# A change to a kernel

A Trainium2 kernel in raw Bass. Each change is traced through the code before it is run; then its result is given, and at the end why.

## The inputs

From the reference program:

~~~python
D_MODEL = 2048
BATCH = 1
SEQ = 256
DEPTH = 1
MIX_WIDTH = D_MODEL
GROUP_WIDTH = MIX_WIDTH // 4
HEAD_DIM = 128
N_HEADS_PER_MIXER = GROUP_WIDTH // HEAD_DIM
CHUNK = 128
SHORT_CONV = 3
CONFORMER_CONV = 31
POOL_WINDOWS = (2, 4, 8, 16)
POOL_GROUP = GROUP_WIDTH // len(POOL_WINDOWS)
D_FF = ((8 * D_MODEL // 3 + 255) // 256) * 256
PLE_DIM = 256
EPS = 1e-6
A_COLS = 2 * GROUP_WIDTH
B_COLS = 3 * GROUP_WIDTH
C_COLS = 2 * GROUP_WIDTH
D_COLS = GROUP_WIDTH
IN_COLS = A_COLS + B_COLS + C_COLS + D_COLS
N_MIXERS = 4
N_SWA = (DEPTH + 3) // N_MIXERS
N_RWKV = (DEPTH + 2) // N_MIXERS
N_MLSTM = (DEPTH + 1) // N_MIXERS
N_FOX = DEPTH // N_MIXERS
SWA_HEAD_DIM = 64
SWA_HEADS = D_MODEL // SWA_HEAD_DIM
SWA_KV_HEADS = SWA_HEADS // 8
SWA_GROUP = SWA_HEADS // SWA_KV_HEADS
SWA_WIDTH = SWA_HEADS * SWA_HEAD_DIM
SWA_KV_WIDTH = SWA_KV_HEADS * SWA_HEAD_DIM
SWA_IN = 2 * SWA_WIDTH + 2 * SWA_KV_WIDTH
SWA_WINDOW = 128
SWA_BLOCK = 128
REL_BUCKETS = 32
RWKV_N_MIX = 6
def setup_inputs(seed=0):
    out = dict(first_inputs(seed))
    for name, value in second_inputs(seed + 1).items():
        if name != "x":
            out[name + "_2"] = value
    return out
def setup_inputs(seed=0):
    import zlib
    import numpy as np
    out = dict(_drawn_inputs(seed))
    spreads = {}
    factors = {'sgu_ln_g': 5.931,
     'sgu_ln_b': 8.0,
     'sgu_b': 4.144,
     'cf_conv_b': 4.358,
     'cf_ln_g': 3.477,
     'cf_ln_b': 8.0,
     'norm_ple_g': 7.846,
     'rel_bias_2': 2.821,
     'swa_norm_2': 4.48,
     'swa_q_gain_2': 8.0,
     'swa_k_gain_2': 8.0,
     'swa_sinks_2': 32.509}
    for name, (base, spread) in spreads.items():
        noise = np.random.default_rng([zlib.crc32(name.encode()), seed]).standard_normal(out[name].shape)
        drawn = base * np.exp(spread * noise) if base else spread * noise
        out[name] = __import__('jax').numpy.asarray(drawn.astype(out[name].dtype))
    for name, factor in factors.items():
        out[name] = (out[name] * factor).astype(out[name].dtype)
    return out
~~~

## The kernel

This version passes the check below. Parts that the changes do not touch are left out, as marked.

~~~python
import numpy as np
from contextlib import ExitStack
import concourse.bass as bass
import concourse.mybir as mybir
F32 = mybir.dt.float32
F32R = mybir.dt.float32r
ALU = mybir.AluOpType
ACT = mybir.ActivationFunctionType
AX = mybir.AxisListType.X
P = 128
D = 2048
S = 256
T = S // P
CW = 512
NG = D // CW
KT = D // P
CK = 2
EPS = 1e-6
RAW = 8
SPL = 4
TAPS = 31
WINDOWS = (2, 4, 8, 16)
HD = 64
HG = 8
MASKED = -1e30
IN_ORDER = (6, 5, 2, 4, 3, 7, 1, 0)
U_G, U_A, U_H, U_CG, U_BG, U_D, U_V, U_U = range(8)
OUT_ROWS = (4, 6, 12, 14, 0, 2, 8, 10)
SWA_ORDER = (4, 0, 1, 2, 3, 5, 6, 7, 8)
UNITS = [(8, e) for e in "adadaaaa"]
UNITS += [(1, "a")] * 4
UNITS += [(8, "d")] * 4
FFN_UNIT = len(UNITS)
# ... lines 34 to 37 left out
PLE_UNIT = len(UNITS)
UNITS += [(8, "a")] * 4
SWA_UNIT = len(UNITS)
UNITS += [(8, "a")] * 9
SO_UNIT = len(UNITS)
UNITS += [(8, "d")] * 4
START = [sum(n for n, _ in UNITS[:u]) for u in range(len(UNITS) + 1)]
PROJ_UNIT, OUT_UNIT = 8, 12
HALVES = "d" + "xx" * 4 + "d" + "dx" + "aa" + "aa" + "dd" + "aa" + "xx" + "dd" + "aa" + "xx"
H_MIX, H_X, H_VEC, H_INIT, H_HC, H_SC, H_BG, H_PZ, H_PO, H_CB, H_CN, H_OA = 0, 1, 9, 10, 12, 14, 16, 18, 20, 22, 24, 26
H_FFN = len(HALVES)
HALVES += "xx" * 4
H_HID = len(HALVES)
HALVES += "xx" * 11
H_PLE = len(HALVES)
HALVES += "xx" * 4
H_SWA = len(HALVES)
HALVES += "xx" * 4
H_K = len(HALVES)
HALVES += "aa"
H_Q, H_PT, H_PV, H_OG = {}, {}, {}, {}
# ... lines 59 to 76 left out
ROUNDS = ((0, 0, 8, 1), (1, 0, 4, 2), (1, 4, 4, 2))
BUSY = (35, 40, 47, 56, 57, 60, 61, 62, 63)
class Lap:
    def __init__(self, oct=0, a=0, d=0, h=0):
        self.oct, self.a, self.d, self.h = oct, a, d, h
    @classmethod
    def at(cls, r, j=0):
        return cls(12 * r + 2 * j, 4 * r + j, 8 * r + j, 8 * r + 2 * j)
ONCE = Lap()
# ... lines 86 to 98 left out
def pool_counts():
    return np.array([[min(t + 1, w) for w in WINDOWS for t in range(16)]], np.float32)
def build(nc, x, p, norm_mix_g, w_in, sgu_ln_g, sgu_ln_b, sgu_w, sgu_b, sc_conv_w, cf_conv_w,
# ... lines 102 to 104 left out
    def rows(w):
        return w.rearrange("l (k p) n -> p (l k) n", p=P)
# ... lines 107 to 110 left out
    with ExitStack() as ctx:
        def sb(name, shape, dt=F32):
            return ctx.enter_context(nc.sbuf_tensor(name, shape, dt))
        def bank(name):
            return ctx.enter_context(nc.psum_tensor(name, [P, 512], F32))
        def sem(name):
            return ctx.enter_context(nc.semaphore(name))
# ... lines 118 to 120 left out
        yh, yl = sb("yh", [P, KT, S], F32R), sb("yl", [P, KT, S], F32R)
        hh, hl = sb("hh", [P, KT, S], F32R), sb("hl", [P, KT, S], F32R)
        resid = sb("resid", [P, T, D])
        wide = sb("wide", [P, T, D])
        big = sb("big", [P, D])
        tile = [sb(f"tile{i}", [P, 1024]) for i in range(8)]
        def tok(i):
            return tile[i][:].rearrange("p (t n) -> p t n", t=T)
        def feat(i):
            return tile[i][:].rearrange("p (k n) -> p k n", k=4)
        conv_term = wide[:, 0, 3 * CW:4 * CW].rearrange("p (i n) -> p i n", i=2)
        ident = sb("ident", [P, P])
        flip = sb("flip", [P, P])
        vec = sb("vec", [P, 114])
        cw = sb("cw", [P, TAPS * 4])
        gfs = sb("gfs", [P, KT])
        gqk = sb("gqk", [P, 1])
        sinks = sb("sinks", [P, 32])
        rcount = sb("rcount", [P, 4, 16])
        first16 = sb("first16", [P, 4, 16])
        minus_half = sb("minus_half", [P, 16])
        ssq = sb("ssq", [P, 4, T, NG])
        ssq_x1 = sb("ssq_x1", [P, T])
        ms = sb("ms", [P, 12, 16])
        eps_ms = sb("eps_ms", [P, 12, 16])
# ... lines 146 to 156 left out
        V_MIX, V_FFN, V_PLE, V_FIN, V_SWA = 0, 16, 32, 48, 64
        V_CB, V_LG, V_LB, V_SC, V_PS, V_SB, V_Q, V_K = 80, 84, 88, 92, 104, 108, 112, 113
        R_X, R_SGU, R_CONF, R_FFN, R_PLE, R_FIN, R_SWA, R_K, R_Q = range(9)
        acc = [[bank(f"acc{i}{t}") for t in range(T)] for i in range(2)]
        tp = [bank(f"tp{i}") for i in range(2)]
        sp = [bank(f"sp{i}") for i in range(2)]
        x_in = [sem(f"x_in{c}") for c in range(8)]
        mix_in = sem("mix_in")
# ... lines 165 to 175 left out
        feat_hi = sem("feat_hi")
        consts = sem("consts")
        masked = sem("masked")
        prod = sem("prod")
# ... lines 180 to 184 left out
        conv = sem("conv")
        conv_terms = sem("conv_terms")
        conv_pool = sem("conv_pool")
        mix_hi = sem("mix_hi")
        mix_ready = sem("mix_ready")
        bias_psum = sem("bias_psum")
        bias_sb = sem("bias_sb")
        sgu_ready = sem("sgu_ready")
        sgu_sum = sem("sgu_sum")
        oa_ready = sem("oa_ready")
        pooled = sem("pooled")
        x1_ready = sem("x1_ready")
        kv_flipped = sem("kv_flipped")
        kv_ready = sem("kv_ready")
        kd_ready = sem("kd_ready")
        q_squares = sem("q_squares")
        scores = sem("scores")
        scored = sem("scored")
        smax = sem("smax")
        expd = sem("expd")
        og_ready = sem("og_ready")
        last_bank = sem("last_bank")
        last_sums = sem("last_sums")
        stored = sem("stored")
        def wait_left(eng, u, lap=ONCE):
            e = UNITS[u][1]
            n = sum(1 for _, o in UNITS[:u + 1] if o == e)
            eng.wait_ge(left[e], n + (lap.a if e == "a" else lap.d))
        def wait_unit(eng, u, lap=ONCE):
            eng.wait_ge(used, START[u + 1] + 8 * lap.oct)
        def taker(h):
            return "a" if HALVES[h] == "a" else "d"
        def wait_half_left(eng, h, lap=ONCE):
            n = sum(1 for i in range(h + 1) if taker(i) == taker(h))
            eng.wait_ge(tp_left[taker(h)], n + (lap.h if taker(h) == "d" else 0))
        def wait_half(eng, h, lap=ONCE):
            eng.wait_ge(tp_ready, h + 1 + lap.h)
        def hi_count(h):
            return sum(1 for i in range(h + 1) if HALVES[i] == "x")
        def bank_of(h):
            return (sp if h in (H_X + 2, H_X + 3, H_X + 6, H_X + 7) else tp)[h % 2]
        def before(h):
            if h in (H_MIX, H_X, H_X + 2, H_X + 3):
                return None
            return h - 4 if H_X + 4 <= h <= H_X + 9 else h - 2
        def half_tile(h):
            return bank_of(h)[:].rearrange("p (k n) -> p k n", k=2)
# ... lines 232 to 234 left out
        small_loads += [
            (tile[0][V_FIN:V_FIN + KT, 0:P], final_norm_g.rearrange("(k p) -> k p", p=P)),
            (tile[0][V_SC:V_SC + 12, 0:P], sc_conv_w.rearrange("l k (c p) -> (l k c) p", p=P)),
            (tile[0][V_SB:V_SB + 4, 0:P], sgu_b.rearrange("l h t -> (l h) t")),
            (tile[0][V_Q:V_Q + 1, 0:HD], swa_q_gain), (tile[0][V_Q:V_Q + 1, HD:P], swa_q_gain),
            (tile[0][V_K:V_K + 1, 0:HD], swa_k_gain), (tile[0][V_K:V_K + 1, HD:P], swa_k_gain),
            (tile[1][0:TAPS * 4, 0:P], cf_conv_w.rearrange("l k (c p) -> (l k c) p", p=P)),
# ... lines 242 to 252 left out
        def conv_operands(lag, f):
            col = 4 * (TAPS - 1 - lag) + f
            return feat(0)[:, f, 0:S - lag], cw[:, col:col + 1], vec[:, V_CB + f:V_CB + f + 1]
        block = ctx.enter_context(nc.Block())
        @block.sync
        def _(sp_):
            def load(s, view, k, col, lap=ONCE):
                if s >= RAW:
                    sp_.wait_ge(lo_ready, s - RAW + 1 + 8 * lap.oct)
                sp_.dma_start(w_raw[:, s % RAW], view[:, bass.ds(k, CK), bass.ds(col, CW)]).then_inc(
                    raw_in[s % RAW], 16)
            for c in range(8):
                cols = slice(S * c, S * (c + 1))
                sp_.dma_start(resid[:, :, cols], x_v[:, :, cols]).then_inc(x_in[c], 16)
                load(c, win_v, CK * c, CW * IN_ORDER[0])
            for dst, src in small_loads:
                sp_.dma_start(dst, src).then_inc(params_in, 16)
            for u in range(1, 8):
                for c in range(8):
                    load(START[u] + c, win_v, CK * c, CW * IN_ORDER[u])
            for j in range(NG):
                load(START[PROJ_UNIT + j], wpp_v, 0, CW * j)
            for j in range(NG):
                for c in range(8):
                    load(START[OUT_UNIT + j] + c, wout_v, OUT_ROWS[c], CW * j)
            def load_pair(s, col, lap=ONCE):
                for c in range(8):
                    load(s + c, wg_v, CK * c, col, lap)
                for c in range(8):
                    load(s + 8 + c, wu_v, CK * c, col, lap)
            load_pair(START[FFN_UNIT], 0)
            with sp_.Fori(0, 2) as r:
                with sp_.Fori(0, 3) as j:
                    load_pair(START[FFN_UNIT + 2], (r * 4 + j) * CW + CW, Lap.at(r, j))
                for d in range(4):
                    for c in range(8):
                        load(START[FFN_UNIT + 8 + d] + c, wd_v, r * KT + CK * c, CW * d, Lap.at(r))
                load_pair(START[FFN_UNIT + 12], r * (4 * CW) + 4 * CW, Lap.at(r))
            base = FFN_UNIT + 26
            with sp_.Fori(0, 2) as j:
                load_pair(START[base], j * CW + 9 * CW, Lap(oct=2 * j))
            for d in range(4):
                for c in range(6):
                    load(START[base + 4 + d] + c, wd_v, 2 * KT + CK * c, CW * d)
            for j in range(NG):
                for c in range(8):
                    load(START[PLE_UNIT + j] + c, wpg_v, CK * c, CW * j)
            for j, col in enumerate(SWA_ORDER):
                for c in range(8):
                    load(START[SWA_UNIT + j] + c, swi_v, CK * c, CW * col)
            for j in range(NG):
                for c in range(8):
                    load(START[SO_UNIT + j] + c, swo_v, CK * c, CW * j)
            for j in range(NG - 1):
                wait_left(sp_, SO_UNIT + j)
                sp_.dma_start(out_v[:, :, CW * j:CW * (j + 1)], resid[:, :, CW * j:CW * (j + 1)]).then_inc(stored, 16)
            for t in range(T):
                sp_.wait_ge(last_sums, t + 1)
                sp_.dma_start(out_v[:, t, 3 * CW:], resid[:, t, 3 * CW:]).then_inc(stored, 16)
            sp_.wait_ge(stored, 16 * (NG - 1 + T))
        @block.gpsimd
        def _(pool):
            pool.memset(ident[:], 0.0).then_inc(consts, 1)
            pool.memset(flip[:], 0.0).then_inc(consts, 1)
            pool.memset(minus_half[:], -0.5).then_inc(consts, 1)
            pool.wait_ge(consts, 3)
            pool.memset(tile[4][32:33, 896:928], 1.0).then_inc(consts, 1)
            pool.wait_ge(consts, 4)
            pool.affine_select(out=ident[:], in_=ident[:], compare_op=ALU.not_equal, fill=1.0, base=0,
                               pattern=[[-1, P]], channel_multiplier=1).then_inc(consts, 1)
            pool.affine_select(out=flip[:], in_=flip[:], compare_op=ALU.not_equal, fill=1.0, base=1 - P,
                               pattern=[[1, P]], channel_multiplier=1).then_inc(consts, 1)
            pool.wait_ge(x_in[3], 16)
            for dst, src in other_loads:
                pool.dma_start(dst, src).then_inc(late_in, 16)
            pool.wait_ge(late_in, 16 * len(other_loads))
            causal = tile[6][:, 0:512].rearrange("p (h n) -> p h n", h=4)
            pool.affine_select(out=causal, in_=causal, compare_op=ALU.is_ge, fill=0.0, base=0,
                               pattern=[[0, 4], [-1, P]], channel_multiplier=1).then_inc(masked, 1)
            def rsqrt(k, src, n, scale):
                pool.wait_ge(want, k + 1)
                pool.tensor_scalar(eps_ms[:, k, 0:n], src, scale, EPS, ALU.mult, ALU.add).then_inc(eps_done, 1)
                pool.wait_ge(eps_done, k + 1)
                pool.tensor_tensor(rs[:, k, 0:n], eps_ms[:, k, 0:n], minus_half[:, 0:n], ALU.pow).then_inc(got, 1)
            rsqrt(R_X, ms[:, R_X, 0:T], T, 1.0 / D)
            pool.wait_ge(bias_sb, 1)
            pool.dma_start(bias_rows, tile[4][0:32, 512:896]).then_inc(bias_out, 16)
            wait_half_left(pool, H_HC + 1)
            for lag in range(TAPS):
                dst, (src, w_, bias) = feat(1)[:, 3, lag:S], conv_operands(lag, 3)
                if lag == 0:
                    pool.tensor_scalar(dst, src, w_, bias, ALU.mult, ALU.add).then_inc(conv_pool, 1)
                    continue
                term = conv_term[:, lag % 2, 0:S - lag]
                pool.tensor_scalar(term, src, w_, None, ALU.mult).then_inc(conv_terms, 1)
                pool.wait_ge(conv_terms, lag)
                pool.wait_ge(conv_pool, lag)
                pool.tensor_tensor(dst, dst, term, ALU.add).then_inc(conv_pool, 1)
            rsqrt(R_SGU, mv[:, :, 1], 8, 1.0)
            rsqrt(R_CONF, cmv[:, :, 1], T, 1.0)
            pool.wait_ge(sgu_ready, 1)
            pool.dma_start(big[:, :], final_norm_g.rearrange("(l n) -> l n", l=1).partition_broadcast(P)).then_inc(bias_in, 16)
            for k in (R_FFN, R_PLE, R_FIN):
                rsqrt(k, ms[:, k, 0:T], T, 1.0 / D)
            rsqrt(R_SWA, ssq_x1[:], T, 1.0 / D)
            def load_bias(g):
                src = bass.AP(bias_rows.tensor, g * HG * 3 * P, [[1, P], [3 * P, HG], [1, 2 * P]])
                pool.dma_start(big[:].rearrange("p (h n) -> p h n", h=HG), src).then_inc(bias_in, 16)
            pool.wait_ge(x1_ready, 1)
            pool.wait_ge(bias_out, 16)
            load_bias(0)
            rsqrt(R_K, ms[:, R_K, 0:8], 8, 1.0 / HD)
            for g in range(4):
                wait_left(pool, SWA_UNIT + 1 + g)
                pool.tensor_tensor(tile[5][:], tile[1][:], tile[1][:], ALU.mult).then_inc(q_squares, 1)
                if g:
                    pool.wait_ge(scored, 3 * g)
                    load_bias(g)
                rsqrt(R_Q + g, ms[:, R_Q + g, :], 16, 1.0 / HD)
        @block.scalar
        def _(act):
            def split(s, lap=ONCE):
                act.wait_ge(raw_in[s % RAW], 16 * (s // RAW + 1) + 16 * lap.oct)
                if s >= SPL:
                    act.wait_ge(used, s - SPL + 1 + 8 * lap.oct)
                act.activation(w_hi[:, s % SPL], w_raw[:, s % RAW], ACT.Copy).then_inc(hi_ready, 1)
            def take(u, dst, func, scale, lap=ONCE):
                wait_unit(act, u, lap)
                for t in range(T):
                    s_ = scale if isinstance(scale, float) else scale[:, t:t + 1]
                    last = act.activation(dst[:, t], acc[u % 2][t][:], func, scale=s_)
                last.then_inc(left["a"], 1)
            def high(h, dst, gains=None, lap=ONCE, halves=2):
                for i in range(halves):
                    wait_half(act, h + i, lap)
                    if gains is None:
                        last = act.activation(dst[:, 2 * i:2 * i + 2], half_tile(h + i), ACT.Copy)
                    else:
                        for k in range(2):
                            last = act.activation(dst[:, 2 * i + k], half_tile(h + i)[:, k], ACT.Copy,
                                                  scale=gains[:, 2 * i + k:2 * i + k + 1])
                    last.then_inc(feat_hi, 1)
            def copy(h, dst, scale=1.0):
                for i in range(2):
                    wait_half(act, h + i)
                    act.activation(dst[:, 512 * i:512 * (i + 1)], tp[(h + i) % 2][:], ACT.Copy,
                                   scale=scale).then_inc(tp_left["a"], 1)
            def square(row, j, junk=6):
                if row or j:
                    act.wait_ge(squares, 8 * row + 2 * j)
                for t in range(T):
                    act.activation(tok(junk)[:, t], resid[:, t, CW * j:CW * (j + 1)], ACT.Square,
                                   accum_out=ssq[:, row, t, j:j + 1]).then_inc(squares, 1)
            rx = rs[:, R_X]
            act.dma_start(tile[0][V_MIX:V_MIX + KT, 0:P], norm_mix_g.rearrange("l (k p) -> (l k) p", p=P)).then_inc(mix_in, 16)
            act.wait_ge(consts, 3)
            act.activation(rden[:, 11, :], minus_half[:, 0:8], ACT.Copy)
            for u in range(8):
                for c in range(8):
                    s = START[u] + c
                    if s == 0:
                        wait_half_left(act, H_MIX)
                        high(H_X, yh[:, 0:2], vec[:, V_MIX:V_MIX + 2], halves=1)
                    split(s)
                    if u == 0 and c:
                        high(H_X + c, yh[:, 2 * c:2 * c + 2], vec[:, V_MIX + 2 * c:V_MIX + 2 * c + 2], halves=1)
                    if u == 0 and c >= 4:
                        square(0, c - 4, junk=2)
# ... lines 421 to 423 left out
                    if (u, c) == (1, 5):
                        wait_half(act, H_INIT + 1)
                        act.activation(hh[:, 12:14], half_tile(H_INIT + 1), ACT.Copy).then_inc(feat_hi, 1)
                        act.wait_ge(bias_psum, 1)
                        act.activation(tile[4][0:32, 512:896], sp[0][0:32, 0:384], ACT.Copy).then_inc(bias_sb, 1)
                    if (u, c) == (2, 7):
                        copy(H_HC, tile[0])
                    if (u, c) == (3, 3):
                        wait_left(act, U_A)
                        take(U_H, tok(2), ACT.Copy, rx)
                    if (u, c) == (4, 7):
                        act.wait_ge(bias_out, 16)
                        copy(H_SC, tile[4])
                    if (u, c) == (5, 3):
                        take(U_BG, tok(2), ACT.Copy, rx)
                    if (u, c) == (6, 1):
                        wait_half_left(act, H_BG + 1)
                        act.activation(hh[:, 0:4], feat(5), ACT.Copy).then_inc(mix_hi, 1)
                    if (u, c) == (6, 3):
                        take(U_D, tok(3), ACT.Copy, rx)
                    if (u, c) == (6, 7):
                        copy(H_PZ, tile[4])
# ... lines 446 to 454 left out
            for j in range(NG):
                for c in range(8):
# ... lines 457 to 459 left out
                    if (j, c) == (0, 1):
# ... lines 461 to 469 left out
                        wait_half_left(act, H_CN + 1)
                        act.activation(hh[:, 12:16], feat(6), ACT.Copy).then_inc(mix_hi, 1)
                    if (j, c) == (0, 3):
                        high(H_OA, hh[:, 8:12])
# ... lines 474 to 508 left out
            with act.Fori(0, 2) as j:
                lap = Lap(2 * j, j, j, 2 * j)
                for c in range(16):
# ... lines 512 to 514 left out
                    if c == 11:
                        wait_left(act, base - 1, lap)
                        take(base, tok(0), ACT.Silu, rf, lap)
            for d in range(4):
                for c in range(6):
# ... lines 520 to 522 left out
                    if d and c == 4:
                        wait_left(act, base + 4 + d - 1)
                        square(2, d - 1)
                    if d and c == 5:
# ... lines 527 to 547 left out
            def exp(g, r):
                n = 3 * g + r
                _, h0, nh, nk = ROUNDS[r]
                act.wait_ge(smax, n + 1)
                sv = tile[(2, 6)[n % 2]][:].rearrange("p (h n) -> p h n", h=nh)
                for i in range(nh):
                    act.activation(sv[:, i], sv[:, i], ACT.Exp, bias=negm[:, n, i:i + 1],
                                   accum_out=ssum[:, n, i:i + 1])
                act.activation(ssink[:, n, 0:nh], ssink[:, n, 0:nh], ACT.Exp).then_inc(expd, 1)
            for v in range(9):
                for c in range(8):
                    split(START[SWA_UNIT + v] + c)
                    if (v, c) == (0, 3):
                        act.wait_ge(x1_ready, 3)
                        take(PLE_UNIT + 3, tok(0), ACT.Sigmoid, rp)
                    if (v, c) == (0, 4):
                        act.wait_ge(x1_ready, 4)
                        square(3, 3)
                    if (v, c) == (0, 5):
                        high(H_SWA + 6, hh[:, 12:16], gfs[:, 12:16])
                    if (v, c) in ((0, 7), (1, 0)):
                        t = v
                        act.wait_ge(x1_ready, 5)
                        act.activation(wide[:, t], resid[:, t], ACT.Square,
                                       accum_out=ssq_x1[:, t:t + 1]).then_inc(squares, 1)
                    if (v, c) == (1, 3):
                        act.wait_ge(prod, 2)
                        take(SWA_UNIT, tok(0), ACT.Copy, rr)
                    if (v, c) == (1, 7):
                        act.wait_ge(kv_flipped, 1)
                        for t in range(T):
                            last = act.activation(tok(0)[:, t], sp[t][:], ACT.Copy)
                        last.then_inc(kv_ready, 1)
                    if (v, c) == (2, 6):
                        copy(H_K, tile[3])
                    if c == 0 and 3 <= v <= 6:
                        copy(H_Q[v - 3], tile[4], gqk[:, 0:1])
                    if c == 0 and v >= 7:
                        high(H_OG[v - 7], yh[:, 4 * (v - 7):4 * (v - 7) + 4])
                    if c == 2 and 4 <= v <= 7:
                        copy(H_PT[v - 4, 2], tile[7])
                    if c == 2 and 3 <= v <= 6:
                        exp(v - 3, 0)
                    if c == 3 and 2 <= v <= 5:
                        take(SWA_UNIT + v - 1, tok(1), ACT.Copy, rr)
                    if c == 3 and v >= 6:
                        if v > 6:
                            act.wait_ge(og_ready, v - 6)
                        take(SWA_UNIT + v - 1, tok(1), ACT.Silu, rr)
                    if c == 4 and 3 <= v <= 6:
                        exp(v - 3, 1)
# ... lines 599 to 615 left out
        def _(dve):
            steps = [0]
            def step(ins):
                steps[0] += 1
                ins.then_inc(vstep, 1)
                dve.wait_ge(vstep, steps[0])
            def split(s, lap=ONCE):
                dve.wait_ge(hi_ready, s + 1 + 8 * lap.oct)
                dve.tensor_tensor(w_lo[:, s % SPL], w_raw[:, s % RAW], w_hi[:, s % SPL].bitcast(F32),
                                  ALU.subtract).then_inc(lo_ready, 1)
            def low(h, dst, hi, gains=None, lap=ONCE, halves=2):
                for i in range(halves):
                    dve.wait_ge(feat_hi, hi_count(h + i) + lap.h)
                    if gains is None:
                        last = dve.tensor_tensor(dst[:, 2 * i:2 * i + 2], half_tile(h + i),
                                                 hi[:, 2 * i:2 * i + 2].bitcast(F32), ALU.subtract)
                    else:
                        for k in range(2):
                            f = 2 * i + k
                            last = dve.scalar_tensor_tensor(dst[:, f], half_tile(h + i)[:, k], gains[:, f:f + 1],
                                                            hi[:, f].bitcast(F32), ALU.mult, ALU.subtract)
                    last.then_inc(tp_left["d"], 1)
            def add_resid(u, j, lap=ONCE):
                wait_unit(dve, u, lap)
                for t in range(T):
                    cols = resid[:, t, CW * j:CW * (j + 1)]
                    last = dve.tensor_tensor(cols, acc[u % 2][t][:], cols, ALU.add)
                last.then_inc(left["d"], 1)
            def request(k, count):
                dve.wait_ge(squares, count)
                dve.tensor_reduce(ms[:, k, 0:T], ssq[:, {R_X: 0, R_FFN: 1, R_PLE: 2, R_FIN: 3}[k]], AX,
                                  ALU.add).then_inc(want, 1)
            rx = rs[:, R_X]
            wait_half(dve, H_MIX)
            dve.tensor_copy(vec[:, V_MIX:V_MIX + KT], tp[H_MIX % 2][:, 0:KT]).then_inc(tp_left["d"], 1)
            def conv_steps(lag):
                for f in range(3):
                    dst, (src, w_, bias) = feat(1)[:, f, lag:S], conv_operands(lag, f)
                    if lag == 0:
                        dve.tensor_scalar(dst, src, w_, bias, ALU.mult, ALU.add).then_inc(conv, 1)
                    else:
                        dve.wait_ge(conv, 3 * (lag - 1) + f + 1)
                        dve.scalar_tensor_tensor(dst, src, w_, dst, ALU.mult, ALU.add).then_inc(conv, 1)
            for u in range(8):
                for c in range(8):
# ... lines 661 to 671 left out
                    if (u, c) == (1, 3):
# ... lines 673 to 676 left out
                        dve.tensor_tensor(gfs[:], vec[:, V_FIN:V_FIN + KT], vec[:, V_SWA:V_SWA + KT],
                                          ALU.mult).then_inc(prod, 1)
                        dve.scalar_tensor_tensor(gqk[:], vec[:, V_Q:V_Q + 1], HD ** -0.5, vec[:, V_K:V_K + 1],
                                                 ALU.mult, ALU.mult)
# ... lines 681 to 716 left out
                    if (u, c) == (5, 7):
                        for i in range(2):
                            wait_half(dve, H_BG + i)
                            part = tile[5][:, 512 * i:512 * (i + 1)]
                            dve.tensor_tensor(part, part, tp[(H_BG + i) % 2][:], ALU.mult).then_inc(tp_left["d"], 1)
                    if (u, c) == (6, 1):
                        dve.wait_ge(mix_hi, 1)
                        dve.tensor_tensor(hl[:, 0:4], feat(5), hh[:, 0:4].bitcast(F32), ALU.subtract).then_inc(mix_ready, 1)
                    if (u, c) == (7, 0):
                        wait_half_left(dve, H_PZ + 1)
# ... lines 727 to 777 left out
            for t in range(T):
                dve.tensor_scalar(tok(4)[:, t], tp[(H_CB + t) % 2][:], cmv[:, t, 0:1], rs[:, R_CONF, t:t + 1],
                                  ALU.subtract, ALU.mult).then_inc(tp_left["d"], 1)
            for j in range(NG):
                for c in range(8):
# ... lines 783 to 793 left out
                    if (j, c) == (0, 2):
                        dve.wait_ge(mix_hi, 2)
                        dve.tensor_tensor(hl[:, 12:16], feat(6), hh[:, 12:16].bitcast(F32), ALU.subtract).then_inc(mix_ready, 1)
                    if (j, c) == (0, 3):
                        low(H_OA, hl[:, 8:12], hh[:, 8:12])
# ... lines 799 to 804 left out
            def hidden(u, lap=ONCE):
                wait_left(dve, u, lap)
                wait_unit(dve, u + 1, lap)
                for t in range(T):
                    last = dve.scalar_tensor_tensor(tok(1)[:, t], acc[(u + 1) % 2][t][:], rf[:, t:t + 1],
                                                    tok(0)[:, t], ALU.mult, ALU.mult)
                last.then_inc(left["d"], 1)
            def pair(s, lap, before, half=None, kt=None, first=False):
                for c in range(16):
                    split(s + c, lap)
                    if c == 3:
                        before()
                    if first and c == 5:
                        low(H_FFN + 6, yl[:, 12:16], yh[:, 12:16], vec[:, V_FFN + 12:V_FFN + 16])
                        request(R_FFN, 16)
                    if kt is not None and c == 5:
                        low(half, hl[:, bass.ds(kt, 4)], hh[:, bass.ds(kt, 4)], None, lap)
# ... lines 822 to 841 left out
            for d in range(4):
                for c in range(6):
# ... lines 844 to 848 left out
                    if d and c == 3:
                        add_resid(base + 4 + d - 1, d - 1)
                    if d and c == 5:
                        q = slice(4 * d - 4, 4 * d)
                        low(H_PLE + 2 * (d - 1), yl[:, q], yh[:, q], vec[:, V_PLE + 4 * d - 4:V_PLE + 4 * d])
            def add_gated(j):
                wait_left(dve, PLE_UNIT + j)
                step(dve.tensor_tensor(tok(0), tok(0), wide[:, :, CW * j:CW * (j + 1)], ALU.mult))
                cols = resid[:, :, CW * j:CW * (j + 1)]
                dve.tensor_tensor(cols, cols, tok(0), ALU.add).then_inc(x1_ready, 1)
            for j in range(NG):
                for c in range(8):
# ... lines 861 to 871 left out
            def query_stats(g):
                dve.wait_ge(q_squares, g + 1)
                dve.tensor_reduce(ms[:, R_Q + g, :], tile[5][:].rearrange("p (h n) -> p h n", n=HD), AX,
                                  ALU.add).then_inc(want, 1)
            def softmax_max(g, r):
                n = 3 * g + r
                t, h0, nh, nk = ROUNDS[r]
                dve.wait_ge(scores, n + 1)
                if r == 0:
                    dve.wait_ge(got, R_Q + g + 1)
                    dve.wait_ge(bias_in, 16 * (g + 2))
                w = P * nk
                sv = tile[(2, 6)[n % 2]][:].rearrange("p (h n) -> p h n", h=nh)
                bias = big[:].rearrange("p (h n) -> p h n", h=HG)
                for i in range(nh):
                    src = sp[i % 2][:, w * (i // 2):w * (i // 2) + w]
                    h = h0 + i
                    last = dve.scalar_tensor_tensor(sv[:, i], src, rs[:, R_Q + g, 8 * t + h:8 * t + h + 1],
                                                    bias[:, h, 0:w], ALU.mult, ALU.add)
                last.then_inc(scored, 1)
                dve.wait_ge(scored, n + 1)
                step(dve.tensor_reduce(smx[:, n, 0:nh], sv, AX, ALU.max))
                snk = sinks[:, HG * g + h0:HG * g + h0 + nh]
                step(dve.tensor_tensor(smx[:, n, 0:nh], smx[:, n, 0:nh], snk, ALU.max))
                dve.tensor_scalar(negm[:, n, 0:nh], smx[:, n, 0:nh], -1.0, None, ALU.mult)
                dve.tensor_tensor(ssink[:, n, 0:nh], snk, smx[:, n, 0:nh], ALU.subtract).then_inc(smax, 1)
            def weighted(g, r):
                n = 3 * g + r
                t, h0, nh, nk = ROUNDS[r]
                dve.wait_ge(expd, n + 1)
                step(dve.tensor_tensor(rden[:, n, 0:nh], ssum[:, n, 0:nh], ssink[:, n, 0:nh], ALU.add))
                step(dve.reciprocal(rden[:, n, 0:nh], rden[:, n, 0:nh]))
                h = H_PV[g, r]
                wait_half(dve, h)
                dst = wide[:, t, CW * g + HD * h0:CW * g + HD * (h0 + nh)].rearrange("p (h n) -> p h n", n=HD)
                src = tp[h % 2][:, 0:HD * nh].rearrange("p (h n) -> p h n", n=HD)
                by = rden[:, n, 0:nh].unsqueeze(2).to_broadcast([P, nh, HD])
                dve.tensor_tensor(dst, src, by, ALU.mult).then_inc(tp_left["d"], 1)
            def gated(g):
                wait_left(dve, SWA_UNIT + 5 + g)
                cols = wide[:, :, CW * g:CW * (g + 1)]
                if g == 3:
                    wait_half_left(dve, H_PV[3, 2])
                dve.tensor_tensor(cols, cols, tok(1), ALU.mult).then_inc(og_ready, 1)
            for v in range(9):
                for c in range(8):
                    split(START[SWA_UNIT + v] + c)
                    if (v, c) == (0, 3):
                        add_gated(3)
# ... lines 921 to 923 left out
                    if (v, c) == (0, 6):
                        dve.wait_ge(got, R_FIN + 1)
                        dve.wait_ge(bias_in, 16)
                        for t in range(T):
                            last = dve.scalar_tensor_tensor(resid[:, t], resid[:, t], rs[:, R_FIN, t:t + 1], big[:],
                                                            ALU.mult, ALU.mult)
                        last.then_inc(x1_ready, 1)
                    if (v, c) == (1, 1):
                        dve.wait_ge(squares, 34)
                        dve.engine_nop().then_inc(want, 1)
                    if (v, c) == (1, 2):
                        dve.wait_ge(got, R_SWA + 1)
                        dve.tensor_tensor(rr[:], rs[:, R_FIN, 0:T], rs[:, R_SWA, 0:T], ALU.mult).then_inc(prod, 1)
                    if (v, c) == (2, 0):
                        dve.wait_ge(kv_ready, 1)
                        kv = tok(0)[:, :, 0:256]
                        step(dve.tensor_tensor(tok(5)[:, :, 0:256], kv, kv, ALU.mult))
                        for t in range(T):
                            last = dve.tensor_reduce(ms[:, R_K, 4 * t:4 * t + 4],
                                                     tok(5)[:, t, 0:256].rearrange("p (h n) -> p h n", n=HD), AX, ALU.add)
                        last.then_inc(want, 1)
                    if (v, c) == (2, 1):
                        dve.wait_ge(got, R_K + 1)
                        for t in range(T):
                            k_ = tok(0)[:, t, 0:256].rearrange("p (h n) -> p h n", n=HD)
                            by = rs[:, R_K, 4 * t:4 * t + 4].unsqueeze(2).to_broadcast([P, 4, HD])
                            kd = tok(2)[:, t].rearrange("p (h d n) -> p h d n", h=4, d=2)
                            for d in range(2):
                                last = dve.tensor_tensor(kd[:, :, d], k_, by, ALU.mult)
                        last.then_inc(kd_ready, 1)
                    if c == 0 and v >= 7:
# ... lines 955 to 983 left out
            for t in range(T):
                dve.wait_ge(last_bank, t + 1)
                cols = resid[:, t, 3 * CW:]
                dve.tensor_tensor(cols, acc[(SO_UNIT + 3) % 2][t][:], cols, ALU.add).then_inc(last_sums, 1)
        @block.tensor
        def _(pe):
            def chunk(s, u, c, xh, xl, lap=ONCE, by_bank=None):
                if c == 0 and u >= 2:
                    wait_left(pe, u - 2, lap)
                pe.wait_ge(lo_ready, s + 1 + 8 * lap.oct)
                n = UNITS[u][0]
                for t in range(T):
                    for k in range(CK):
                        f = CK * c + k
                        dst, tk = acc[u % 2][t][:], slice(P * t, P * (t + 1))
                        pe.matmul(dst, xh[:, f, tk], w_lo[:, s % SPL, k], start=(f == 0), stop=False)
                        pe.matmul(dst, xh[:, f, tk], w_hi[:, s % SPL, k], start=False, stop=False)
                        last = pe.matmul(dst, xl[:, f, tk], w_hi[:, s % SPL, k], start=False,
                                         stop=(f == CK * n - 1))
                    if by_bank is not None:
                        last.then_inc(by_bank, 1)
                if by_bank is None:
                    last.then_inc(used, 1)
            def free(h, lap=ONCE):
                if before(h) is not None:
                    wait_half_left(pe, before(h), lap)
            def to_features(h, src, lap=ONCE):
                for i in range(2):
                    free(h + i, lap)
                    for k in range(2):
                        for t in range(T):
                            f = 2 * i + k
                            last = pe.transpose(half_tile(h + i)[:, k, P * t:P * (t + 1)],
                                                src[:, t, P * f:P * (f + 1)], ident[:])
                    last.then_inc(tp_ready, 1)
            def blocks(h, src, n=8):
                for b in range(n):
                    i = b // 4
                    if b % 4 == 0:
                        free(h + i)
                    last = pe.transpose(tp[(h + i) % 2][:, P * (b % 4):P * (b % 4 + 1)], src(b), ident[:])
                    if b % 4 == 3:
                        last.then_inc(tp_ready, 1)
            def keep_busy(n):
                for _ in range(n):
                    pe.matmul(acc[1][0][:, 0:P], ident[:], ident[:], start=True, stop=True)
            pe.wait_ge(consts, 5)
            keep_busy(5)
            pe.wait_ge(mix_in, 16)
            pe.transpose(tp[H_MIX % 2][:, 0:KT], tile[0][0:KT, 0:P], ident[0:KT, 0:KT]).then_inc(tp_ready, 1)
            def turn_x(c):
                pe.wait_ge(x_in[c], 16)
                free(H_X + c)
                for k in range(2):
                    for t in range(T):
                        f = CK * c + k
                        last = pe.transpose(half_tile(H_X + c)[:, k, P * t:P * (t + 1)],
                                            resid[:, t, P * f:P * (f + 1)], ident[:])
                last.then_inc(tp_ready, 1)
            def first_chunk(c):
                def products(xs, ws, start, stop):
                    for t in range(T):
                        for k in range(CK):
                            f = CK * c + k
                            last = pe.matmul(acc[0][t][:], xs[:, f, P * t:P * (t + 1)], ws[:, c % SPL, k],
                                             start=start and f == 0, stop=stop and f == KT - 1)
                    return last
                pe.wait_ge(feat_hi, hi_count(H_X + c))
                pe.wait_ge(hi_ready, c + 1)
                products(yh, w_hi, True, False)
                if c < 7:
                    turn_x(c + 1)
                pe.wait_ge(lo_ready, c + 1)
                products(yh, w_lo, False, False)
                wait_half_left(pe, H_X + c)
                products(yl, w_hi, False, True).then_inc(used, 1)
            turn_x(0)
            keep_busy(4)
            for u in range(8):
                for c in range(8):
                    if u == 0:
                        first_chunk(c)
                    else:
                        chunk(START[u] + c, u, c, yh, yl)
                    if (u, c) == (1, 0):
                        pe.wait_ge(consts, 6)
                        pe.wait_ge(params_in, 16 * len(small_loads))
                        free(H_VEC)
                        pe.transpose(tp[H_VEC % 2][:, 0:114], tile[0][0:114, 0:P], ident[0:114, 0:114])
                        pe.transpose(tp[H_VEC % 2][:, P:P + 124], tile[1][0:124, 0:P],
                                     ident[0:124, 0:124]).then_inc(tp_ready, 1)
                        pe.wait_ge(masked, 1)
                        blocks(H_INIT, lambda b: tile[6][:, P * b:P * (b + 1)], 4)
                        free(H_INIT + 1)
                        for k in range(2):
                            for t in range(T):
                                last = pe.transpose(half_tile(H_INIT + 1)[:, k, P * t:P * (t + 1)],
                                                    tok(5)[:, 0, 256 * t + P * k:256 * t + P * (k + 1)], ident[:])
                        last.then_inc(tp_ready, 1)
                        pe.matmul(sp[0][0:32, 0:384], tile[4][0:33, 896:928], tile[4][0:33, 0:384],
                                  start=True, stop=True).then_inc(bias_psum, 1)
                    if (u, c) == (2, 4):
                        wait_left(pe, U_A)
# ... lines 1087 to 1096 left out
                    if (u, c) == (7, 2):
                        pe.wait_ge(pooled, 1)
                        for f in range(4):
                            if f % 2 == 0:
                                free(H_PO + f // 2)
                            last = pe.matmul(half_tile(H_PO + f // 2)[:, f % 2], tile[7][:, 512 + P * f:512 + P * (f + 1)],
                                             feat(5 + f % 2)[:, f], start=True, stop=True)
                            if f % 2:
                                last.then_inc(tp_ready, 1)
# ... lines 1106 to 1140 left out
            def pair(s, u, lap, half=None, first=False):
                for c in range(16):
                    if first and c == 6:
                        wait_half_left(pe, H_FFN + 7)
                    chunk(s + c, u + c // 8, c % 8, yh, yl, lap)
                    if first and c == 2:
                        wait_left(pe, OUT_UNIT + 3)
                        to_features(H_FFN + 6, resid[:, :, 3 * CW:])
                    if half is not None and c == 2:
                        wait_left(pe, u - 1, lap)
                        to_features(half, tok(1), lap)
# ... lines 1152 to 1171 left out
            for d in range(4):
                for c in range(6):
                    u = base + 4 + d
                    if (d, c) == (0, 0):
                        wait_half_left(pe, H_HID + 19)
# ... lines 1177 to 1179 left out
                    if (d, c) == (0, 2):
                        wait_left(pe, base + 3)
                        to_features(H_HID + 20, tok(1))
                    if d and c == 2:
# ... lines 1184 to 1199 left out
            def score(g, r):
                n = 3 * g + r
                t, h0, nh, nk = ROUNDS[r]
                if n:
                    pe.wait_ge(scored, n)
                if r == 0:
                    wait_half_left(pe, H_Q[g] + 1)
                w = P * nk
                for i in range(nh):
                    h = h0 + i
                    rows_ = slice(HD * (h % 2), HD * (h % 2) + HD)
                    last = pe.matmul(sp[i % 2][:, w * (i // 2):w * (i // 2) + w],
                                     feat(4)[rows_, h // 2, P * t:P * (t + 1)], feat(3)[rows_, g, 2 * P - w:2 * P],
                                     start=True, stop=True)
                last.then_inc(scores, 1)
            def turn(g, r):
                n = 3 * g + r
                pe.wait_ge(expd, n + 1)
                blocks(H_PT[g, r], lambda b: tile[(2, 6)[n % 2]][:, P * b:P * (b + 1)])
            def weigh(g, r):
                t, h0, nh, nk = ROUNDS[r]
                wait_half_left(pe, H_PT[g, r] + 1)
                h = H_PV[g, r]
                free(h)
                for i in range(nh):
                    for k in range(nk):
                        last = pe.matmul(tp[h % 2][:, HD * i:HD * (i + 1)], tile[7][:, P * (nk * i + k):P * (nk * i + k + 1)],
                                         tok(0)[:, T - nk + k, 256 + HD * g:256 + HD * (g + 1)], start=(k == 0), stop=(k == nk - 1))
                last.then_inc(tp_ready, 1)
            for v in range(9):
                for c in range(8):
                    u = SWA_UNIT + v
                    if (v, c) == (0, 0):
                        wait_half_left(pe, H_SWA + 5)
                    if (v, c) == (0, 6):
                        wait_half_left(pe, H_SWA + 7)
                    chunk(START[u] + c, u, c, hh, hl)
                    if (v, c) == (0, 2):
                        pe.wait_ge(x1_ready, 4)
                        to_features(H_SWA + 6, resid[:, :, 3 * CW:])
                    if (v, c) == (1, 4):
                        wait_left(pe, SWA_UNIT)
                        for t in range(T):
                            last = pe.matmul(sp[t][:], flip[:], tok(0)[:, T - 1 - t], start=True, stop=True)
                        last.then_inc(kv_flipped, 1)
                    if (v, c) == (2, 3):
                        pe.wait_ge(kd_ready, 1)
                        to_features(H_K, tok(2))
                    if c == 0 and 3 <= v <= 6:
                        score(v - 3, 1)
                    if c == 1 and 4 <= v <= 7:
                        weigh(v - 4, 2)
                    if c == 2 and 3 <= v <= 6:
                        turn(v - 3, 0)
                        score(v - 3, 2)
                    if c == 3 and 3 <= v <= 6:
                        weigh(v - 3, 0)
# ... lines 1257 to 1284 left out
_INS = ["x", "p", "norm_mix_g", "w_in", "sgu_ln_g", "sgu_ln_b", "sgu_w", "sgu_b", "sc_conv_w", "cf_conv_w",
# ... lines 1286 to 1288 left out
def kernel(**inputs):
# ... lines 1290 to 1295 left out
    for name in _INS:
        a = _np.ascontiguousarray(inputs[name])
        arrays[f"in_{name}"] = a
        args.append(nc.dram_tensor(f"in_{name}", a.shape, _mybir.dt.from_np(a.dtype), kind="ExternalInput").ap())
    for name, a in (("buckets", bucket_rows()), ("counts", pool_counts())):
        arrays[f"const_{name}"] = a
        args.append(nc.dram_tensor(f"const_{name}", a.shape, _mybir.dt.float32, kind="ExternalInput").ap())
    out = nc.dram_tensor("out", (1, S, D), _mybir.dt.float32, kind="ExternalOutput").ap()
    bias_rows = nc.dram_tensor("bias_rows", (32, 3 * P), _mybir.dt.float32, kind="Internal").ap()
# ... lines 1305 to 1308 left out
~~~

## The check

Each version is built for the chip and then run in the instruction-level simulator with its race detector on. The run must end, and the outputs must be finite and agree with the reference within bounds. A version can fail by a data race, a semaphore race, a deadlock, NaN or inf, wrong values, a read of memory that it has not written, or a refusal by the build. The simulator fills memory that was never written with NaN and refuses most reads of bytes that still belong to an earlier tile. The race detector takes semaphore waits and drains, with what follows from them, as order. Queue order serves between TensorE's matmuls and transposes, except in the row-tile case below; on another engine it does not order a compute instruction's write after an earlier compute instruction's read, whatever the distance. It also counts as data races, when nothing orders them, two engines on one PSUM bank and 32-partition quadrant, reads included; two matmuls from different row tiles of one tiling mode into one bank and quadrant; and two Pool instructions in which different Q7 cores both read or both write the same 16 partitions, the cores being counted from each operand's start partition. A wait on an engine's compute instruction covers its earlier compute instructions. Most reads of SBUF or PSUM bytes last written under another tensor's name are refused, padding included.

## Change 1, to the kernel above

~~~diff
--- before.py
+++ after.py
@@ -130,7 +130,6 @@
             return tile[i][:].rearrange("p (k n) -> p k n", k=4)
         conv_term = wide[:, 0, 3 * CW:4 * CW].rearrange("p (i n) -> p i n", i=2)
         ident = sb("ident", [P, P])
-        flip = sb("flip", [P, P])
         vec = sb("vec", [P, 114])
         cw = sb("cw", [P, TAPS * 4])
         gfs = sb("gfs", [P, KT])
@@ -194,8 +193,6 @@
         oa_ready = sem("oa_ready")
         pooled = sem("pooled")
         x1_ready = sem("x1_ready")
-        kv_flipped = sem("kv_flipped")
-        kv_ready = sem("kv_ready")
         kd_ready = sem("kd_ready")
         q_squares = sem("q_squares")
         scores = sem("scores")
@@ -313,15 +310,13 @@
         @block.gpsimd
         def _(pool):
             pool.memset(ident[:], 0.0).then_inc(consts, 1)
-            pool.memset(flip[:], 0.0).then_inc(consts, 1)
             pool.memset(minus_half[:], -0.5).then_inc(consts, 1)
+            pool.wait_ge(consts, 2)
+            pool.affine_select(out=ident[:], in_=ident[:], compare_op=ALU.not_equal, fill=1.0, base=0,
+                               pattern=[[-1, P]], channel_multiplier=1).then_inc(consts, 1)
             pool.wait_ge(consts, 3)
             pool.memset(tile[4][32:33, 896:928], 1.0).then_inc(consts, 1)
             pool.wait_ge(consts, 4)
-            pool.affine_select(out=ident[:], in_=ident[:], compare_op=ALU.not_equal, fill=1.0, base=0,
-                               pattern=[[-1, P]], channel_multiplier=1).then_inc(consts, 1)
-            pool.affine_select(out=flip[:], in_=flip[:], compare_op=ALU.not_equal, fill=1.0, base=1 - P,
-                               pattern=[[1, P]], channel_multiplier=1).then_inc(consts, 1)
             pool.wait_ge(x_in[3], 16)
             for dst, src in other_loads:
                 pool.dma_start(dst, src).then_inc(late_in, 16)
@@ -405,7 +400,7 @@
                                    accum_out=ssq[:, row, t, j:j + 1]).then_inc(squares, 1)
             rx = rs[:, R_X]
             act.dma_start(tile[0][V_MIX:V_MIX + KT, 0:P], norm_mix_g.rearrange("l (k p) -> (l k) p", p=P)).then_inc(mix_in, 16)
-            act.wait_ge(consts, 3)
+            act.wait_ge(consts, 2)
             act.activation(rden[:, 11, :], minus_half[:, 0:8], ACT.Copy)
             for u in range(8):
                 for c in range(8):
@@ -573,11 +568,6 @@
                     if (v, c) == (1, 3):
                         act.wait_ge(prod, 2)
                         take(SWA_UNIT, tok(0), ACT.Copy, rr)
-                    if (v, c) == (1, 7):
-                        act.wait_ge(kv_flipped, 1)
-                        for t in range(T):
-                            last = act.activation(tok(0)[:, t], sp[t][:], ACT.Copy)
-                        last.then_inc(kv_ready, 1)
                     if (v, c) == (2, 6):
                         copy(H_K, tile[3])
                     if c == 0 and 3 <= v <= 6:
@@ -887,7 +877,7 @@
                     src = sp[i % 2][:, w * (i // 2):w * (i // 2) + w]
                     h = h0 + i
                     last = dve.scalar_tensor_tensor(sv[:, i], src, rs[:, R_Q + g, 8 * t + h:8 * t + h + 1],
-                                                    bias[:, h, 0:w], ALU.mult, ALU.add)
+                                                    bias[:, h, 0:w][:, ::-1], ALU.mult, ALU.add)
                 last.then_inc(scored, 1)
                 dve.wait_ge(scored, n + 1)
                 step(dve.tensor_reduce(smx[:, n, 0:nh], sv, AX, ALU.max))
@@ -935,7 +925,7 @@
                         dve.wait_ge(got, R_SWA + 1)
                         dve.tensor_tensor(rr[:], rs[:, R_FIN, 0:T], rs[:, R_SWA, 0:T], ALU.mult).then_inc(prod, 1)
                     if (v, c) == (2, 0):
-                        dve.wait_ge(kv_ready, 1)
+                        wait_left(dve, SWA_UNIT)
                         kv = tok(0)[:, :, 0:256]
                         step(dve.tensor_tensor(tok(5)[:, :, 0:256], kv, kv, ALU.mult))
                         for t in range(T):
@@ -1027,7 +1017,7 @@
             def keep_busy(n):
                 for _ in range(n):
                     pe.matmul(acc[1][0][:, 0:P], ident[:], ident[:], start=True, stop=True)
-            pe.wait_ge(consts, 5)
+            pe.wait_ge(consts, 3)
             keep_busy(5)
             pe.wait_ge(mix_in, 16)
             pe.transpose(tp[H_MIX % 2][:, 0:KT], tile[0][0:KT, 0:P], ident[0:KT, 0:KT]).then_inc(tp_ready, 1)
@@ -1066,7 +1056,7 @@
                     else:
                         chunk(START[u] + c, u, c, yh, yl)
                     if (u, c) == (1, 0):
-                        pe.wait_ge(consts, 6)
+                        pe.wait_ge(consts, 4)
                         pe.wait_ge(params_in, 16 * len(small_loads))
                         free(H_VEC)
                         pe.transpose(tp[H_VEC % 2][:, 0:114], tile[0][0:114, 0:P], ident[0:114, 0:114])
@@ -1209,7 +1199,7 @@
                     h = h0 + i
                     rows_ = slice(HD * (h % 2), HD * (h % 2) + HD)
                     last = pe.matmul(sp[i % 2][:, w * (i // 2):w * (i // 2) + w],
-                                     feat(4)[rows_, h // 2, P * t:P * (t + 1)], feat(3)[rows_, g, 2 * P - w:2 * P],
+                                     feat(4)[rows_, h // 2, P * t:P * (t + 1)], feat(3)[rows_, g, 0:w],
                                      start=True, stop=True)
                 last.then_inc(scores, 1)
             def turn(g, r):
@@ -1224,7 +1214,7 @@
                 for i in range(nh):
                     for k in range(nk):
                         last = pe.matmul(tp[h % 2][:, HD * i:HD * (i + 1)], tile[7][:, P * (nk * i + k):P * (nk * i + k + 1)],
-                                         tok(0)[:, T - nk + k, 256 + HD * g:256 + HD * (g + 1)], start=(k == 0), stop=(k == nk - 1))
+                                         tok(0)[:, k, 256 + HD * g:256 + HD * (g + 1)], start=(k == 0), stop=(k == nk - 1))
                 last.then_inc(tp_ready, 1)
             for v in range(9):
                 for c in range(8):
@@ -1237,11 +1227,6 @@
                     if (v, c) == (0, 2):
                         pe.wait_ge(x1_ready, 4)
                         to_features(H_SWA + 6, resid[:, :, 3 * CW:])
-                    if (v, c) == (1, 4):
-                        wait_left(pe, SWA_UNIT)
-                        for t in range(T):
-                            last = pe.matmul(sp[t][:], flip[:], tok(0)[:, T - 1 - t], start=True, stop=True)
-                        last.then_inc(kv_flipped, 1)
                     if (v, c) == (2, 3):
                         pe.wait_ge(kd_ready, 1)
                         to_features(H_K, tok(2))
~~~

### Trace

1. Hunks in order.
 - `flip`, `kv_flipped` and `kv_ready` are deleted.
 - Pool start: the flip memset and flip `affine_select` go. The ident `affine_select` moves ahead of the `tile[4][32:33, 896:928]` memset, and `consts` is renumbered.
 - ACT first wait: `consts` 3 becomes 2.
 - ACT (1,7): the copy `sp[t]` to `tok(0)` goes.
 - DVE `softmax_max`: the bias operand becomes `bias[:, h, 0:w][:, ::-1]`.
 - DVE (2,0): `kv_ready` becomes `wait_left(dve, SWA_UNIT)`.
 - PE: `consts` 5 becomes 3, and 6 becomes 4.
 - PE `score`: `feat(3)[rows_, g, 2P-w:2P]` becomes `0:w`.
 - PE `weigh`: `tok(0)[:, T-nk+k]` becomes `tok(0)[:, k]`.
 - PE (1,4): the flip matmuls into `sp[0]`, `sp[1]` go.

2. The `consts` count. Pool: memset ident (1), memset minus_half (2), wait 2, affine ident (3), wait 3, memset tile[4] (4), wait 4. Can ACT's `wait_ge(consts, 2)` pass before minus_half is written? The third increment cannot exist before both memsets have posted, because the affine sits behind wait 2. So 2 means both memsets. PE's wait 3 can only be met by the affine, since the tile[4] memset waits for 3; ident is complete before `keep_busy(5)`. PE's wait 4 at (1,0) covers the ones row used in the `bias_psum` matmul. Each value has one set of increments behind it.

3. Pool neighbours. The tile[4] memset starts at partition 32 and the affine at 0, so different Q7 cores could be involved. The Trainium skill's GPSIMD page says consecutive Pool instructions are no barrier between the cores; `pool.wait_ge(consts, 3)` stands between them, and wait 4 follows the memset. The first two memsets both start at partition 0 and write different tensors. No collision arises there.

4. Key order, by hand. Previously the flip matmul put input row 127-p of tile T-1-t into row p of tile t, so flipped index j held key s = 255-j. For r=0 (t=0, nk=1, w=128) columns 128..255 were keys 127..0, paired with bias index j' = 127-s. For r=1 (t=1, w=256) the bias index was 255-s. Now column s of `feat(3)[..., 0:w]` is key s, if `feat(3)` is in natural order. `kd = tok(2)[:, t]` is written from `tok(0)[:, t]`; `to_features(H_K, tok(2))` places tile t at `P*t`, and `copy(H_K, tile[3])` keeps that. So natural order holds.

5. Does the reversed bias pair correctly? `[::-1]` of `0:w` gives element w-1-s at column s: 127-s for r=0, 255-s for r=1 and r=2. Since `load_bias` makes `big[p,h,n]` the row value at p+n, r=0 reads p+127-s, with query p: distance+127. For r=1, query 128+p, it reads p+255-s: again distance+127. Both match the old values, masks included. The slice falls after the limit `0:w`, so w=128 does not take the far half.

6. Is the reversed operand legal? `bias` is 3-D, `h` drops a dimension as in `rs[:, R_X]` later sliced `scale[:, t:t+1]`, so `[:, ::-1]` acts on the free dim. Partition step is unchanged. An operand is a start address and step/count pairs, and the Trainium skill's VectorE performance conditions list step -1 among unit steps, so a negative element step is encodable. The start is element w-1 of the row, 4-byte aligned. `src` stays the only PSUM tensor input, with the bias in SBUF. Whether the slicing code accepts a negative step is builder behaviour not settled by any printed line; the instruction itself is fine.

7. Values. `turn` transposes block b = nk*i+k of `sv`, so for head i block k now holds keys 128k..128k+127. `weigh` multiplies by `tok(0)[:, k, 256+64g : 256+64(g+1)]`, the rows of tile k. For r=0, nk=1: tile 0, formerly flipped tile 1, which was input tile 0. For r=2, nk=2: tiles 0 then 1. Probabilities and V pair up. Maximum and sum do not depend on order.

8. Who orders K at DVE (2,0)? `wait_left(dve, SWA_UNIT)`: the unit is "a", so the wait is on `left["a"]` at that unit's count; `take(SWA_UNIT, tok(0), ACT.Copy, rr)` at ACT (1,3) ends with `last.then_inc(left["a"], 1)`, and a wait on that covers its t=0 half. The next "a" increment comes later on the same engine. ACT no longer writes tile[0] afterwards in the printed unit code, so no write races the reads at (2,0) and (2,1).

9. Who orders V for PE? The wait at (1,4) is gone. `chunk` at (2,0) with u = SWA_UNIT+2 calls `wait_left(pe, u - 2, lap)`, which is SWA_UNIT. Every `weigh` comes after it, the first printed at v=3. Ordered. The earlier reader of tile[0], `add_gated(3)` on DVE at (0,3), precedes `prod` 2, which ACT waits for before the take.

10. Did the old chain protect other buffers? DVE at (2,0) writes tile[5] and at (2,1) tile[2], with `wait_left(dve, SWA_UNIT)` needing ACT only up to (1,3). Printed ACT work between (1,3) and the removed (1,7) is split alone, touching w_raw and w_hi. Pool's next write of tile[5] follows `rsqrt(R_K, ...)`, which waits for `want` raised after DVE's reduction of it. No new overlap appears.

11. The `sp` banks. Without the flip matmuls, the last printed earlier use is `bias_psum` into `sp[0]`, read by ACT at (1,5) of the projection, and the x halves read by ACT and DVE. Does score 0, which skips the `scored` wait, collide with those reads? PE has since waited on `lo_ready` for hundreds of later slices; DVE raises those after `hi_ready` from ACT. Both readers are covered. The score matmuls use start=True, and even heads keep rows 0:64 in `sp[0]`, odd heads 64:128 in `sp[1]`, so the row-tile split is unaltered. The score sites for r=0, and possible other `sp` users, are in left-out lines; `wait_half_left(pe, H_Q[g] + 1)` inside `score` still orders r=0 behind the query copy.

12. Waits left behind. `kv_flipped` and `kv_ready` have no printed waiter remaining, and `flip` no printed reader. `wait_left(dve, SWA_UNIT)` at DVE (2,0) needs only ACT (1,3), which needs `prod` 2 from DVE (1,2) and the unit's chunks. PE (2,3) waits `kd_ready` from DVE (2,1), whose `got` R_K+1 comes from Pool after `want`; DVE's split at (2,1) needs ACT's split, which needs the load and PE's `used` from four slices earlier. No cycle.

13. Weighing: indices, ordering and counts all close. The riskiest new access is the reversed bias read, closed by w-1-s equalling the former index in both widths; the next is DVE's read of `tok(0)`, closed by `last.then_inc(left["a"], 1)`. A small residue remains for the negative slice in the builder and for left-out lines. The forecast is a pass.

Verdict before the run: it passes the check (chance of passing: 87 in 100).

### Result

The version passed the check. It also gave the right result on a Trainium2 chip.

## Why change 1 passed

A near version failed with a data race:

~~~text
RaceCondition: Serialization hazard (Pool instruction with Q7 core 2 writing SBUF partitions 32-47 then Pool instruction with Q7 core 0 writing SBUF partitions 32-47): the earlier instruction is Pool instruction #8 and engine Pool is only synchronized with Pool instructions through #6 when the current instruction issues; two Q7 cores both reading, or both writing, the same 16 SBUF partitions at the same time can corrupt data and hang the Pool engine (seen on trn2 hardware). Make the Pool engine wait for the earlier instruction's completion before it issues the current one.
Earlier instruction:
[cut]
~~~

From that version to this one:

~~~diff
--- before.py
+++ after.py
@@ -315,5 +315,7 @@
             pool.affine_select(out=ident[:], in_=ident[:], compare_op=ALU.not_equal, fill=1.0, base=0,
                                pattern=[[-1, P]], channel_multiplier=1).then_inc(consts, 1)
+            pool.wait_ge(consts, 3)
             pool.memset(tile[4][32:33, 896:928], 1.0).then_inc(consts, 1)
+            pool.wait_ge(consts, 4)
             pool.wait_ge(x_in[3], 16)
             for dst, src in other_loads:
~~~

The place most easily broken is the reshuffled Pool start. Before the change, the `tile[4][32:33, 896:928]` memset stood between `wait_ge(consts, 3)` and `wait_ge(consts, 4)`. Now the ident `affine_select` has moved ahead of it. That instruction writes from partition 0, so partitions 32-47 belong to core 2. The memset's operand starts at partition 32, so core 0 serves them. The new `pool.wait_ge(consts, 3)` lets the memset issue only after the affine's increment, the third.

The near version lacks that wait and the following `wait_ge(consts, 4)`. Its message, core 2 writing 32-47 and then core 0 writing 32-47, fits exactly affine then memset: the memset is the only Pool compute write printed that starts at partition 32, and of the printed Pool instructions before it only the affine is not covered by `pool.wait_ge(consts, 2)`. The message states the rule: two cores must not both write the same 16 partitions unless Pool waits for the earlier instruction. The GPSIMD page agrees that consecutive Pool instructions are no barrier. Wait 4 likewise separates the memset from the later causal `affine_select`; leaving out only that wait was not run.

The rest of the rewrite holds by matching orders: natural keys in `feat(3)[rows_, g, 0:w]`, bias reversed after its `0:w` limit, V tile `k`. The removed chain is replaced by `wait_left(dve, SWA_UNIT)` for K, and by PE's `wait_left(pe, u - 2, lap)` for V.

The trace in hindsight. Step 3 decided the risk that the near version met: it placed `pool.wait_ge(consts, 3)` between the affine and the memset, though it said only that different cores "could be involved" and did not work out core 2 against core 0 on partitions 32-47. Steps 4, 5 and 7 recount correctly: bias index 127-s for w=128 and 255-s for w=256, both distance+127.

Step 13 ranked the reversed bias as riskiest; its key and bias arithmetic closes that. The result settles step 6's doubt that the builder accepts a negative slice. Steps 10 to 12 rested partly on left-out lines, such as the r=0 score sites; the run met no fault there.

To carry over. When Pool setup instructions are reordered, count Q7 cores from each operand's start partition, and find a completion wait between two that write the same 16 partitions from different cores.
